# A change to a kernel

A Trainium2 kernel in Tile. Each change is traced through the code before it is run; then its result is given, and at the end why.

## The reference

~~~python
import jax, jax.numpy as jnp
from jax import lax
import numpy as np
D_MODEL = 2048
BATCH = 1
SEQ = 256
DEPTH = 1
D_A = D_MODEL
HGRN_HEAD_DIM = 128
N_HGRN_HEADS = D_A // HGRN_HEAD_DIM
D_B = D_MODEL
CONV_GROUP_DIM = 128
N_CONV_GROUPS = D_B // CONV_GROUP_DIM
CONV_WIDTH = 3
D_MIX = D_A + D_B
CHUNK = 64
PLE_DIM = 256
EPS = 1e-6
IN_SIZES = (D_A, D_A, D_A, D_A, D_A, D_B, D_B, D_B, D_B)
D_IN_TOTAL = sum(IN_SIZES)
IN_SPLITS = tuple(int(s) for s in np.cumsum(IN_SIZES)[:-1])
kernel_name = 'hymba_hgrn2_shortconv_bidir_encoder'
def _rmsnorm(x, w):
    xf = x.astype(jnp.float32)
    xf = xf * lax.rsqrt(jnp.mean(xf * xf, axis=-1, keepdims=True) + EPS)
    return (xf * w.astype(jnp.float32)).astype(x.dtype)
def _head_rmsnorm(o, w):
    b, s, _ = o.shape
    of = o.astype(jnp.float32).reshape(b, s, N_HGRN_HEADS, HGRN_HEAD_DIM)
    of = of * lax.rsqrt(jnp.mean(of * of, axis=-1, keepdims=True) + EPS)
    return (of.reshape(b, s, D_A) * w.astype(jnp.float32)).astype(o.dtype)
def _to_chunks(t):
    b, s, _ = t.shape
    return t.reshape(b, s // CHUNK, CHUNK, N_HGRN_HEADS, HGRN_HEAD_DIM).transpose(0, 3, 1, 2, 4)
def _from_chunks(t):
    b, h, n, c, d = t.shape
    return t.transpose(0, 2, 3, 1, 4).reshape(b, n * c, h * d)
def _gla_chunked(q, k, v, log_f):
    b = jnp.cumsum(log_f, axis=-2)
    b_mid = b[..., CHUNK // 2 - 1:CHUNK // 2, :]
    b_last = b[..., -1:, :]
    q_rel = q * jnp.exp(b - b_mid)
    k_rel = k * jnp.exp(b_mid - b)
    scores = jnp.einsum('bhntk,bhnsk->bhnts', q_rel, k_rel)
    mask = jnp.tril(jnp.ones((CHUNK, CHUNK), dtype=bool))
    scores = jnp.where(mask, scores, 0.0)
    o_intra = jnp.einsum('bhnts,bhnsv->bhntv', scores, v)
    q_in = q * jnp.exp(b)
    k_st = k * jnp.exp(b_last - b)
    kv = jnp.einsum('bhnsk,bhnsv->bhnkv', k_st, v)
    decay = jnp.exp(b_last[..., 0, :])
    def step(state, inp):
        d_n, kv_n = inp
        return d_n[..., None] * state + kv_n, state
    bsz, h = q.shape[0], q.shape[1]
    s0 = jnp.zeros((bsz, h, HGRN_HEAD_DIM, HGRN_HEAD_DIM), q.dtype)
    _, s_prev = lax.scan(step, s0, (jnp.moveaxis(decay, 2, 0), jnp.moveaxis(kv, 2, 0)))
    s_prev = jnp.moveaxis(s_prev, 0, 2)
    o_inter = jnp.einsum('bhntk,bhnkv->bhntv', q_in, s_prev)
    return o_intra + o_inter
def _hgrn2_direction(q, v, f_logit, lb, reverse):
    f = lb + (1.0 - lb) * jax.nn.sigmoid(f_logit)
    log_f = jnp.log(f)
    k = 1.0 - f
    if reverse:
        q, v, k, log_f = (jnp.flip(t, axis=1) for t in (q, v, k, log_f))
    o = _from_chunks(_gla_chunked(_to_chunks(q), _to_chunks(k), _to_chunks(v), _to_chunks(log_f)))
    if reverse:
        o = jnp.flip(o, axis=1)
    return o
def _hgrn2_bidirectional(q, v, f_fwd, f_bwd, lb):
    dt = q.dtype
    q32, v32 = q.astype(jnp.float32), v.astype(jnp.float32)
    o = (_hgrn2_direction(q32, v32, f_fwd.astype(jnp.float32), lb[0], False)
         + _hgrn2_direction(q32, v32, f_bwd.astype(jnp.float32), lb[1], True))
    return o.astype(dt)
def _short_conv(u, w):
    pad = CONV_WIDTH // 2
    return lax.conv_general_dilated(
        u, w[:, None, :].astype(u.dtype), window_strides=(1,), padding=((pad, pad),),
        dimension_numbers=('NWC', 'WIO', 'NWC'), feature_group_count=D_B)
def setup_inputs(seed: int = 0) -> dict:
    key = jax.random.key(seed)
    ks = jax.random.split(key, 13)
    nrm = jax.random.normal
    return {
        'x': nrm(ks[0], (BATCH, SEQ, D_MODEL), jnp.float32),
        'p': nrm(ks[1], (DEPTH, BATCH, SEQ, PLE_DIM), jnp.float32),
        'norm_w': 1.0 + 0.02 * nrm(ks[2], (DEPTH, D_MODEL), jnp.float32),
        'w_in': nrm(ks[3], (DEPTH, D_MODEL, D_IN_TOTAL), jnp.float32) * D_MODEL ** -0.5,
        'lb_theta': 0.1 * nrm(ks[4], (2, DEPTH + 1, D_A), jnp.float32),
        'hgrn_norm_w': 1.0 + 0.02 * nrm(ks[5], (DEPTH, D_A), jnp.float32),
        'conv_w': nrm(ks[6], (DEPTH, CONV_WIDTH, D_B), jnp.float32) * CONV_WIDTH ** -0.5,
        'conv_norm_w': 1.0 + 0.02 * nrm(ks[7], (DEPTH, D_B), jnp.float32),
        'w_out': nrm(ks[8], (DEPTH, D_MIX, D_MODEL), jnp.float32) * D_MIX ** -0.5,
        'w_ple': nrm(ks[9], (DEPTH, PLE_DIM, D_MODEL), jnp.float32) * PLE_DIM ** -0.5,
        'w_ple_gate': nrm(ks[10], (DEPTH, D_MODEL, D_MODEL), jnp.float32) * D_MODEL ** -0.5,
        'final_norm_w': 1.0 + 0.02 * nrm(ks[11], (D_MODEL,), jnp.float32),
    }
def reference(x, p, norm_w, w_in, lb_theta, hgrn_norm_w, conv_w, conv_norm_w,
              w_out, w_ple, w_ple_gate, final_norm_w):
    h = x
    lb_all = jnp.cumsum(jax.nn.softmax(lb_theta.astype(jnp.float32), axis=1), axis=1)
    for i in range(DEPTH):
        hn = _rmsnorm(h, norm_w[i])
        proj = hn @ w_in[i]
        q, v, f_fwd, f_bwd, z_a, b_gate, c_gate, h_b, z_b = jnp.split(proj, IN_SPLITS, axis=-1)
        o_a = _hgrn2_bidirectional(jax.nn.silu(q), v, f_fwd, f_bwd, lb_all[:, i])
        o_a = _head_rmsnorm(o_a, hgrn_norm_w[i]) * jax.nn.silu(z_a)
        y_b = b_gate * _short_conv(c_gate * h_b, conv_w[i])
        o_b = _rmsnorm(y_b, conv_norm_w[i]) * jax.nn.silu(z_b)
        h = h + jnp.concatenate([o_a, o_b], axis=-1) @ w_out[i]
        gate = jax.nn.sigmoid(h @ w_ple_gate[i])
        h = h + (p[i] @ w_ple[i]) * gate
    return _rmsnorm(h, final_norm_w)
_drawn_inputs = setup_inputs
def setup_inputs(seed=0):
    import zlib
    import numpy as np
    out = dict(_drawn_inputs(seed))
    spreads = {}
    factors = {'norm_w': 3.346,
     'lb_theta': 8.0,
     'hgrn_norm_w': 8.0,
     'conv_norm_w': 8.0,
     'final_norm_w': 2.913}
    for name, (base, spread) in spreads.items():
        noise = np.random.default_rng([zlib.crc32(name.encode()), seed]).standard_normal(out[name].shape)
        drawn = base * np.exp(spread * noise) if base else spread * noise
        out[name] = __import__('jax').numpy.asarray(drawn.astype(out[name].dtype))
    for name, factor in factors.items():
        out[name] = (out[name] * factor).astype(out[name].dtype)
    return out
~~~

## The kernel

This version passes the check below.

~~~python
from contextlib import ExitStack
import concourse.bass as bass
import concourse.tile as tile
from concourse import mybir
from concourse.masks import make_identity
from concourse._compat import with_exitstack
F32 = mybir.dt.float32
F32R = mybir.dt.float32r
U32 = mybir.dt.uint32
AF = mybir.ActivationFunctionType
ALU = mybir.AluOpType
PSUM = bass.MemoryType.PSUM
P = 128
D = 2048
T = 256
NKT = D // P
NH = 16
CH = 64
EPS = 1e-6
C_Q, C_V, C_FF, C_FB, C_ZA, C_BG, C_CG, C_HB, C_ZB = (D * i for i in range(9))
class Stream:
    def __init__(self, nc, rawp, splp, ahead):
        self.nc, self.rawp, self.splp, self.ahead = nc, rawp, splp, ahead
        self.todo = []
        self.raw = None
        self.where = []
        self.n_parts = 0
        self.parts = []
    def add(self, src, k, n, pieces=1, before=None):
        i = len(self.todo)
        self.todo.append((src, k, n, pieces, before))
        ids = [self.n_parts + h for h in range(k * n // 1024)]
        self.where += [(i, h) for h in range(len(ids))]
        self.n_parts += len(ids)
        return ids
    def ensure(self, upto):
        nc = self.nc
        while len(self.parts) <= min(upto, self.n_parts - 1):
            i = len(self.parts)
            j, h = self.where[i]
            src, k, n, pieces, before = self.todo[j]
            if h == 0:
                self.raw = self.rawp.tile([P, 2048], F32, tag="raw", name=f"raw{j}")
                dst = self.raw[:, : k * n].rearrange("p (k n) -> p k n", n=n)
                srcv = src.rearrange("(k p) n -> p k n", p=P)
                for q in range(pieces):
                    ks = slice(q * k // pieces, (q + 1) * k // pieces)
                    if before is not None:
                        before(q)
                    nc.sync.dma_start(dst[:, ks], srcv[:, ks])
            half = self.raw[:, h * 1024 : (h + 1) * 1024].rearrange("p (k n) -> p k n", n=n)
            part = self.splp.tile([P, 2048], F32R, tag="spl", name=f"spl{i}")
            v = part.rearrange("p (k s n) -> p k s n", s=2, n=n)
            nc.scalar.copy(out=v[:, :, 0, :], in_=half)
            nc.vector.tensor_tensor(out=v[:, :, 1, :], in0=half, in1=v[:, :, 0, :], op=ALU.subtract)
            self.parts.append(v)
    def get(self, i):
        self.ensure(i + self.ahead)
        return self.parts[i]
@with_exitstack
def tile_hymba_encoder(
    ctx: ExitStack,
    tc: tile.TileContext,
    x: bass.AP,
    p: bass.AP,
    norm_w: bass.AP,
    w_in: bass.AP,
    lb_theta: bass.AP,
    hgrn_norm_w: bass.AP,
    conv_w: bass.AP,
    conv_norm_w: bass.AP,
    w_out: bass.AP,
    w_ple: bass.AP,
    w_ple_gate: bass.AP,
    final_norm_w: bass.AP,
    out: bass.AP,
):
    nc = tc.nc
    act, dve, pool, pe = nc.scalar, nc.vector, nc.gpsimd, nc.tensor
    const = ctx.enter_context(tc.tile_pool(name="const", bufs=1))
    rawp = ctx.enter_context(tc.tile_pool(name="rawp", bufs=3))
    splp = ctx.enter_context(tc.tile_pool(name="splp", bufs=5))
    xsp = ctx.enter_context(tc.tile_pool(name="xsp", bufs=1))
    psg = ctx.enter_context(tc.tile_pool(name="psg", bufs=4, space=PSUM))
    psm = ctx.enter_context(tc.tile_pool(name="psm", bufs=1, space=PSUM))
    x2 = x[0].rearrange("(m p) d -> p m d", p=P)
    out2 = out[0].rearrange("(m p) d -> p m d", p=P)
    xctx = ExitStack()
    xp = xctx.enter_context(tc.tile_pool(name="xp", bufs=1, side="right"))
    xr = xp.tile([P, 2, D], F32, name="xr")
    def load_x(c):
        nc.sync.dma_start(xr[:, :, c * 512 : (c + 1) * 512], x2[:, :, c * 512 : (c + 1) * 512])
    nwr = const.tile([32, P], F32, name="nwr")
    dve.memset(nwr, 0.0)
    load_x(0)
    nc.scalar.dma_start(nwr[0:16], norm_w.rearrange("o (c p) -> (o c) p", p=P))
    ident = const.tile([P, P], F32, name="ident")
    make_identity(nc, ident)
    epst = const.tile([P, 1], F32, name="epst")
    pool.memset(epst, EPS)
    ones = const.tile([P, 1], F32, name="ones")
    pool.memset(ones, 1.0)
    vrow = const.tile([P, 2, P], F32, name="vrow")
    pool.memset(vrow, 0.0)
    nc.gpsimd.dma_start(vrow[16:32, 0, :], hgrn_norm_w.rearrange("o (c p) -> (o c) p", p=P))
    nc.gpsimd.dma_start(vrow[32:48, 0, :], conv_norm_w.rearrange("o (c p) -> (o c) p", p=P))
    nc.gpsimd.dma_start(vrow[48:96, 0, :], conv_w.rearrange("o j (c p) -> (o j c) p", p=P))
    nc.gpsimd.dma_start(vrow[0:64, 1, :], lb_theta.rearrange("d j (c p) -> (d j c) p", p=P))
    nps = psm.tile([P, 512], F32, tag="o", name="nps")
    nw = const.tile([P, 32], F32, name="nw")
    pe.transpose(nps[:, :32], nwr, ident[0:32, 0:32])
    dve.tensor_copy(nw, nps[:, :32])
    vcol = const.tile([P, 2, P], F32, name="vcol")
    hgw = vcol[:, 0, 16:32]
    cnw = vcol[:, 0, 32:48]
    cvw = vcol[:, 0, 48:96]
    th = vcol[:, 1, 0:64].rearrange("p (d j c) -> p d j c", d=2, j=2)
    mx = const.tile([P, 2, 16], F32, name="mx")
    et = const.tile([P, 2, 2, 16], F32, name="et")
    esum = const.tile([P, 2, 16], F32, name="esum")
    lb = const.tile([P, 2, 16], F32, name="lb")
    oml = const.tile([P, 2, 16], F32, name="oml")
    noml = const.tile([P, 2, 16], F32, name="noml")
    def vectors():
        vps = psm.tile([P, 512], F32, tag="o", name="vps")
        for j in range(2):
            pe.transpose(vps[:, j * P : (j + 1) * P], vrow[:, j, :], ident)
        dve.tensor_copy(vcol.rearrange("p a b -> p (a b)"), vps[:, :256])
        dve.tensor_tensor(out=mx, in0=th[:, :, 0, :], in1=th[:, :, 1, :], op=ALU.max)
        for j in range(2):
            dve.tensor_tensor(out=et[:, :, j, :], in0=th[:, :, j, :], in1=mx, op=ALU.subtract)
        act.activation(et.rearrange("p a b c -> p (a b c)"), et.rearrange("p a b c -> p (a b c)"), AF.Exp)
        dve.tensor_tensor(out=esum, in0=et[:, :, 0, :], in1=et[:, :, 1, :], op=ALU.add)
        dve.reciprocal(out=esum, in_=esum)
        dve.tensor_tensor(out=lb, in0=et[:, :, 0, :], in1=esum, op=ALU.mult)
        dve.tensor_scalar(lb, lb, 2.0**-63, None, op0=ALU.max)
        dve.tensor_tensor(out=oml, in0=et[:, :, 1, :], in1=esum, op=ALU.mult)
        dve.tensor_scalar(noml, oml, -1.0, None, op0=ALU.mult)
    smask = const.tile([P, T], F32, name="smask")
    pool.memset(smask, 1.0)
    pool.memset(smask.rearrange("p (c t) -> p c t", t=CH)[:, :, 0:1], 0.0)
    tri = const.tile([P, 4, P], F32, name="tri")
    pool.memset(tri, 1.0)
    for j in range(4):
        sgn = 1 if j < 2 else -1
        pool.affine_select(
            out=tri[:, j, :], in_=tri[:, j, :], compare_op=ALU.is_ge, fill=0.0, base=0,
            pattern=[[sgn, P]], channel_multiplier=-sgn,
        )
    scm = [const.tile([P, 4, P], F32, name=f"scm{j}") for j in range(2)]
    for t in scm:
        pool.memset(t, 0.0)
    scps = psm.tile([P, 4, P], F32, tag="sc", name="scps")
    dve.memset(scps, 0.0)
    ws = Stream(nc, rawp, splp, 3)
    def add_block256(c0):
        ids = []
        for h in range(2):
            before = None
            if not ws.todo:
                before = lambda q: load_x(1) if q else None
            elif len(ws.todo) == 1:
                before = lambda q: load_x(2 + q)
            ids += ws.add(
                w_in[0, h * 1024 : (h + 1) * 1024, c0 : c0 + 256], 8, 256, 2 if before else 1, before
            )
        return ids
    def add_block512(w, nk, c0):
        ids = []
        for h in range(nk // 4):
            ids += ws.add(w[h * 512 : (h + 1) * 512, c0 : c0 + 512], 4, 512)
        return ids
    blocks = {}
    for i in range(8):
        for c in (C_FF, C_FB, C_Q, C_ZA, C_V):
            blocks[c, i] = add_block256(c + 256 * i)
    for i in range(8):
        for c in (C_CG, C_HB, C_BG, C_ZB):
            blocks[c, i] = add_block256(c + 256 * i)
    oblocks = [add_block512(w_out[0], 32, 512 * j) for j in range(4)]
    gblocks, pblocks = [], []
    for j in range(4):
        pblocks.append(ws.add(w_ple[0, :, 512 * j : 512 * (j + 1)], 2, 512))
        gblocks.append(add_block512(w_ple_gate[0], 16, 512 * j))
    pend = []
    now = [0]
    def at(dt, fn):
        pend.append((now[0] + dt, len(pend), fn))
    def tick():
        now[0] += 1
        due = sorted(e for e in pend if e[0] <= now[0])
        for e in due:
            pend.remove(e)
        for e in due:
            e[2]()
    xs = xsp.tile([P, NKT, 2, T], F32R, tag="act", name="xs")
    def x_chunk(c):
        for kk in (2 * c, 2 * c + 1):
            tp = psm.tile([P, 2, T], F32, tag=("tr", "kv")[kk % 2], name=f"xt{kk}")
            for k in range(2):
                kt = 2 * kk + k
                for m in range(2):
                    pe.transpose(tp[:, k, m * P : (m + 1) * P], xr[:, m, kt * P : (kt + 1) * P], ident)
            for k in range(2):
                kt = 2 * kk + k
                act.activation(xs[:, kt, 0, :], tp[:, k, :], AF.Copy, scale=nw[:, kt : kt + 1])
                dve.scalar_tensor_tensor(
                    out=xs[:, kt, 1, :], in0=tp[:, k, :], scalar=nw[:, kt : kt + 1],
                    in1=xs[:, kt, 0, :], op0=ALU.mult, op1=ALU.subtract,
                )
    rx = const.tile([P, 2], F32, name="rx")
    rbc = const.tile([P, T], F32, name="rbc")
    rbc2 = const.tile([P, T], F32, name="rbc2")
    def x_norms():
        ss8 = const.tile([P, 2, 4], F32, name="ss8")
        junk = xp.tile([P, 512], F32, name="xjunk")
        junk2 = xp.tile([P, 512], F32, name="xjunk2")
        for c in range(4):
            cs = slice(c * 512, (c + 1) * 512)
            act.activation(junk, xr[:, 0, cs], AF.Square, accum_out=ss8[:, 0, c : c + 1])
            dve.scalar_tensor_tensor(
                out=junk2, in0=xr[:, 1, cs], scalar=1.0, in1=xr[:, 1, cs], op0=ALU.mult, op1=ALU.mult,
                accum_out=ss8[:, 1, c : c + 1],
            )
        dve.tensor_reduce(out=rx, in_=ss8, op=ALU.add, axis=mybir.AxisListType.X)
        act.activation(rx, rx, AF.Sqrt, bias=epst, scale=1.0 / D)
        dve.reciprocal(out=rx, in_=rx)
        rps = psm.tile([P, 512], F32, tag="o", name="rps")
        for m in range(2):
            rw = xp.tile([P, P], F32, name=f"rw{m}")
            dve.tensor_copy(rw, rx[:, m : m + 1].broadcast_to([P, P]))
            pe.matmul(rps[:, m * P : (m + 1) * P], lhsT=rw, rhs=ident, start=True, stop=True)
        dve.tensor_copy(rbc, rps[:, :T])
        dve.tensor_tensor(out=rbc2, in0=rbc, in1=rbc, op=ALU.mult)
    def gemm_in(c, i, token_major):
        acc = [psg.tile([P, 2, T], F32, tag="g", name=f"a{c}_{i}_{m}") for m in range(2)]
        ids = blocks[c, i]
        for g in range(4):
            if (c, i) == (C_FF, 0):
                x_chunk(g)
            w = ws.get(ids[g])
            for k in range(4):
                kt = 4 * g + k
                for m in range(2):
                    a = acc[m].rearrange("p a b -> p (a b)")
                    if token_major:
                        lh, ll = xs[:, kt, 0, m * P : (m + 1) * P], xs[:, kt, 1, m * P : (m + 1) * P]
                        rf, rh = w[:, k, :, :].rearrange("p s n -> p (s n)"), w[:, k, 0, :]
                    else:
                        lh, ll = w[:, k, 0, m * P : (m + 1) * P], w[:, k, 1, m * P : (m + 1) * P]
                        rf, rh = xs[:, kt, :, :].rearrange("p s n -> p (s n)"), xs[:, kt, 0, :]
                    if kt == 0:
                        pe.matmul(a, lhsT=lh, rhs=rf, start=True, stop=False)
                        pe.matmul(a[:, :T], lhsT=ll, rhs=rh, start=False, stop=False)
                    else:
                        pe.matmul(a[:, :T], lhsT=ll, rhs=rh, start=False, stop=False)
                        pe.matmul(a, lhsT=lh, rhs=rf, start=False, stop=(kt == NKT - 1))
                tick()
        return acc
    def evac(acc, dst, tmpp, token_major=False):
        for m in range(2):
            r = tmpp.tile([P, T], F32, tag="r", name="r", bufs=3)
            if token_major:
                act.activation(r, acc[m][:, 1, :], AF.Copy, scale=rx[:, m : m + 1])
                dve.scalar_tensor_tensor(
                    out=dst(m), in0=acc[m][:, 0, :], scalar=rx[:, m : m + 1], in1=r, op0=ALU.mult, op1=ALU.add
                )
            else:
                act.copy(out=r, in_=acc[m][:, 1, :])
                dve.tensor_tensor(out=dst(m), in0=acc[m][:, 0, :], in1=r, op=ALU.add)
    def by_norms(t, r, n):
        pool.tensor_tensor(out=t, in0=t, in1=r.unsqueeze(1).broadcast_to([P, n, T]), op=ALU.mult)
    def c64(t):
        return t.rearrange("p h (c t) -> p h c t", t=CH)
    def finish_pair(i, ogz, ss):
        rs = ap_.tile([P, 4], F32, tag="rs", name=f"rs{i}", bufs=2)
        act.activation(rs, ss, AF.Sqrt, bias=epst, scale=1.0 / P)
        dve.reciprocal(out=rs, in_=rs)
        for m in range(2):
            for h in range(2):
                dve.tensor_scalar(
                    ogz[:, m, h, :], ogz[:, m, h, :], rs[:, 2 * m + h : 2 * m + h + 1], None, op0=ALU.mult
                )
        def s5(h):
            hd = 2 * i + h
            tp = psm.tile([P, 512], F32, tag="tr", name=f"ogt{hd}")
            for m in range(2):
                pe.transpose(tp[:, m * P : (m + 1) * P], ogz[:, m, h, :], ident)
            act.activation(mixa[:, hd, 0, :], tp[:, :T], AF.Copy, scale=hgw[:, hd : hd + 1])
            dve.scalar_tensor_tensor(
                out=mixa[:, hd, 1, :], in0=tp[:, :T], scalar=hgw[:, hd : hd + 1],
                in1=mixa[:, hd, 0, :], op0=ALU.mult, op1=ALU.subtract,
            )
        for h in range(2):
            at(16 + 8 * h, lambda h=h: s5(h))
    last_pair = [None]
    gx = const.tile([P, 2, 2, 5], F32, name="gx")
    pool.memset(gx, 0.0)
    def mix_pair(i, xf, qt, zt, vt):
        by_norms(xf.rearrange("p a b t -> p (a b) t"), rbc, 4)
        by_norms(qt, rbc, 2)
        act.activation(xf.rearrange("p a b c -> p (a b c)"), xf.rearrange("p a b c -> p (a b c)"), AF.Sigmoid)
        for n, t in (("q", qt), ("z", zt)):
            sg = ap_.tile([P, 2, T], F32, tag="sg", name=f"s{n}{i}")
            act.activation(sg, t, AF.Sigmoid)
            pool.tensor_tensor(out=t, in0=t, in1=sg, op=ALU.mult)
        lf = ap_.tile([P, 2, 2, T], F32, tag="lf", name=f"lf{i}")
        for d in range(2):
            for h in range(2):
                hd = 2 * i + h
                act.activation(
                    lf[:, d, h, :], xf[:, d, h, :], AF.Ln,
                    bias=lb[:, d, hd : hd + 1], scale=oml[:, d, hd : hd + 1],
                )
                dve.tensor_scalar(
                    xf[:, d, h, :], xf[:, d, h, :], noml[:, d, hd : hd + 1], oml[:, d, hd : hd + 1],
                    op0=ALU.mult, op1=ALU.add,
                )
        if last_pair[0] is not None:
            last_pair[0]()
        pf = ap_.tile([P, 2, 2, T], F32, tag="pf", name=f"pf{i}")
        dd = ap_.tile([P, 2, 2, T], F32, tag="dd", name=f"dd{i}")
        pv = [pf[:, d] for d in range(2)]
        dv = [dd[:, d] for d in range(2)]
        lfl = lf.rearrange("p a b c -> p (a b c)")
        for h in range(2):
            dve.tensor_tensor_scan(
                out=pv[0][:, h, :], data0=smask, data1=lf[:, 0, h, :], initial=0.0, op0=ALU.mult, op1=ALU.add
            )
            o = (2 + h) * T - 1
            dve.tensor_tensor_scan(
                out=pv[1][:, h, :], data0=lfl[:, o : o + T], data1=smask, initial=0.0, op0=ALU.add, op1=ALU.mult
            )
        pf4, pb4, df4, db4 = c64(pv[0]), c64(pv[1]), c64(dv[0]), c64(dv[1])
        lb4 = c64(lf[:, 1])
        for h in range(2):
            dve.tensor_tensor(
                out=df4[:, h], in0=pf4[:, h], in1=pf4[:, h, :, 31:32].broadcast_to([P, 4, CH]), op=ALU.subtract
            )
            dve.tensor_tensor(
                out=db4[:, h], in0=pb4[:, h, :, 32:33].broadcast_to([P, 4, CH]), in1=pb4[:, h], op=ALU.subtract
            )
        ge = ap_.tile([P, 2, 2, 5], F32, tag="ge", name=f"ge{i}", bufs=2)
        gf, gb = gx[:, 0, :, 1:4], gx[:, 1, :, 1:4]
        dve.tensor_tensor(out=gf, in0=df4[:, :, 0:3, 63], in1=pf4[:, :, 1:4, 31], op=ALU.add)
        dve.tensor_tensor(out=gb, in0=pb4[:, :, 1:4, 32], in1=lb4[:, :, 0:3, 63], op=ALU.add)
        dve.tensor_tensor(out=gb, in0=gb, in1=db4[:, :, 0:3, 63], op=ALU.subtract)
        act.activation(ge.rearrange("p a b c -> p (a b c)"), gx.rearrange("p a b c -> p (a b c)"), AF.Exp)
        for d in range(2):
            act.activation(pv[d], dv[d], AF.Exp)
            act.activation(dv[d], dv[d], AF.Exp, scale=-1.0)
            dve.tensor_tensor(out=dv[d], in0=xf[:, d], in1=dv[d], op=ALU.mult)
            dve.tensor_tensor(out=pv[d], in0=qt, in1=pv[d], op=ALU.mult)
        qr, kr = pf, dd
        kc = ap_.tile([P, 2, 2, P], F32, tag="kc", name=f"kc{i}")
        qc = ap_.tile([P, 2, 2, P], F32, tag="qc", name=f"qc{i}")
        for dst, src, d, half in ((kc, kr, 0, 0), (qc, qr, 0, 1), (kc, kr, 1, 1), (qc, qr, 1, 0)):
            g = ge[:, d, :, 1 - half : 5 - half : 3]
            pool.tensor_tensor(
                out=c64(dst[:, d]), in0=c64(src[:, d, :, half * P : (half + 1) * P]),
                in1=g.unsqueeze(3).broadcast_to([P, 2, 2, CH]), op=ALU.mult,
            )
        ogz = ap_.tile([P, 2, 2, P], F32, tag="ogz", name=f"ogz{i}", bufs=2)
        ss = ap_.tile([P, 4], F32, tag="ss", name=f"ss{i}", bufs=2)
        st = {}
        def s1(h):
            tp = psm.tile([P, 512], F32, tag="tr", name=f"kt{i}_{h}")
            for d in range(2):
                pe.transpose(tp[:, d * P : (d + 1) * P], kc[:, d, h, :], ident)
            ktile = ap_.tile([P, 2, P], F32, tag="kt", name=f"kts{i}_{h}")
            act.copy(out=ktile.rearrange("p a b -> p (a b)"), in_=tp[:, : 2 * P])
            st["kt", h] = ktile
        def s2(h):
            for hf in range(2):
                for d in range(2):
                    c0, c1 = 2 * hf, 2 * hf + 1
                    first, second = (c0, c1) if d == 0 else (c1, c0)
                    sc = scps[:, 2 * d + hf, :]
                    def mm(lhsT, s0, n, rhs, t0, w):
                        pe.matmul(sc[s0 : s0 + n, t0 : t0 + w], lhsT=lhsT, rhs=rhs, start=True, stop=True)
                    def diag(c, kt, ko, more):
                        e, l = (0, 32) if d == 0 else (32, 0)
                        o = CH * (c - c0)
                        q = qr[:, d, h, CH * c : CH * c + CH]
                        if more:
                            q = qc[:, d, h, :]
                            ql = q[:, 32:128] if d == 0 else q[:, 0:96]
                            mm(kt[:, ko + e : ko + e + 32], o + e, 32, q, 0, 128)
                            mm(kt[:, ko + l : ko + l + 32], o + l, 32, ql, 32 if d == 0 else 0, 96)
                        else:
                            mm(kt[:, ko + e : ko + e + 32], o + e, 32, q, o, 64)
                            mm(kt[:, ko + l : ko + l + 32], o + l, 32, q[:, l : l + 32], o + l, 32)
                    leaves = hf == d
                    if leaves:
                        of = CH * (first - c0)
                        mm(kc[:, d, h, of : of + CH], of, 64, qr[:, d, h, CH * second : CH * second + CH],
                           CH * (second - c0), 64)
                    diag(first, kr[:, d, h, :], CH * first, not leaves)
                    diag(second, kr[:, d, h, :], CH * second, False)
            sm = scm[h]
            dve.copy_predicated(sm, tri.bitcast(U32), scps)
            s = ap_.tile([P, 2, P], F32, tag="s", name=f"s{i}_{h}", bufs=2)
            pool.tensor_tensor(out=s, in0=sm[:, 0:2, :], in1=sm[:, 2:4, :], op=ALU.add)
            st["s", h] = s
        def s3(h):
            kv = psm.tile([P, 512], F32, tag="kv", name=f"kv{i}_{h}")
            for d in range(2):
                pe.matmul(
                    kv[:, d * P : (d + 1) * P], lhsT=st["kt", h][:, d, :], rhs=vt[:, d, h * P : (h + 1) * P],
                    start=True, stop=True,
                )
            sv = ap_.tile([P, 2, P], F32, tag="sv", name=f"sv{i}_{h}")
            dve.tensor_tensor(
                out=sv, in0=kv[:, : 2 * P].rearrange("p (d v) -> p d v", d=2),
                in1=ge[:, :, h, 2:3].broadcast_to([P, 2, P]), op=ALU.mult,
            )
            st["sv", h] = sv
        def s4(h):
            o = psm.tile([P, 512], F32, tag="o", name=f"o{i}_{h}")
            for m in range(2):
                om = o[:, m * P : (m + 1) * P]
                pe.matmul(om, lhsT=st["s", h][:, m, :], rhs=vt[:, m, h * P : (h + 1) * P], start=True, stop=False)
                pe.matmul(om, lhsT=qc[:, 1 - m, h, :], rhs=st["sv", h][:, 1 - m, :], start=False, stop=True)
            junk = ap_.tile([P, P], F32, tag="jk", name=f"jk{i}_{h}")
            for m in range(2):
                act.activation(
                    junk, o[:, m * P : (m + 1) * P], AF.Square, accum_out=ss[:, 2 * m + h : 2 * m + h + 1]
                )
            dve.tensor_tensor(
                out=ogz[:, :, h, :], in0=o[:, : 2 * P].rearrange("p (m v) -> p m v", m=2),
                in1=zt[:, :, h * P : (h + 1) * P], op=ALU.mult,
            )
        base = 20
        for h in range(2):
            at(base + 14 * h, lambda h=h: s1(h))
            at(base + 14 * h + 2, lambda h=h: s2(h))
            at(base + 14 * h + 6, lambda h=h: s3(h))
            at(base + 14 * h + 12, lambda h=h: s4(h))
        last_pair[0] = lambda: finish_pair(i, ogz, ss)
    acc0 = gemm_in(C_FF, 0, False)
    x_norms()
    vectors()
    xctx.close()
    mctx = ExitStack()
    mixp = mctx.enter_context(tc.tile_pool(name="mixp", bufs=1, side="right", reuse_waits="tile"))
    mixa = mixp.tile([P, NH, 2, T], F32R, name="mixa")
    actx = ExitStack()
    ap_ = actx.enter_context(tc.tile_pool(name="ap", bufs=1, side="right", reuse_waits="tile"))
    for i in range(8):
        xf = ap_.tile([P, 2, 2, T], F32, tag="xf", name=f"xf{i}", bufs=2)
        evac(acc0 if i == 0 else gemm_in(C_FF, i, False), lambda m: xf[:, 0, m, :], ap_)
        evac(gemm_in(C_FB, i, False), lambda m: xf[:, 1, m, :], ap_)
        qt = ap_.tile([P, 2, T], F32, tag="qt", name=f"qt{i}")
        evac(gemm_in(C_Q, i, False), lambda m: qt[:, m, :], ap_)
        zt = ap_.tile([P, 2, T], F32, tag="zt", name=f"zt{i}")
        evac(gemm_in(C_ZA, i, True), lambda m: zt[:, m, :], ap_, True)
        vt = ap_.tile([P, 2, T], F32, tag="vt", name=f"vt{i}")
        mix_pair(i, xf, qt, zt, vt)
        evac(gemm_in(C_V, i, True), lambda m: vt[:, m, :], ap_, True)
    mixb = None
    if True:
        bctx = ExitStack()
        ctmp = bctx.enter_context(tc.tile_pool(name="ctmp", bufs=1, side="left"))
        ub = [ctmp.tile([P, 2, T + 2], F32, name=f"ub{j}") for j in range(2)]
        for t in ub:
            pool.memset(t, 0.0)
        ysum = ctmp.tile([P, 2, T], F32, name="ysum")
        pool.memset(ysum, 0.0)
        for i in range(8):
            cg = ctmp.tile([P, 2, T], F32, tag="cg", name=f"cg{i}", bufs=2)
            evac(gemm_in(C_CG, i, False), lambda m: cg[:, m, :], ctmp)
            hb = ctmp.tile([P, 2, T], F32, tag="hb", name=f"hb{i}", bufs=2)
            evac(gemm_in(C_HB, i, False), lambda m: hb[:, m, :], ctmp)
            if i == 0:
                last_pair[0]()
            u = ub[i % 2]
            by_norms(cg, rbc2, 2)
            pool.tensor_tensor(out=u[:, :, 1 : T + 1], in0=cg, in1=hb, op=ALU.mult)
            for m in range(2):
                ct = 2 * i + m
                dve.tensor_scalar(cg[:, m, :], u[:, m, 0:T], cvw[:, ct : ct + 1], None, op0=ALU.mult)
                for j in (1, 2):
                    dve.scalar_tensor_tensor(
                        out=cg[:, m, :], in0=u[:, m, j : j + T], scalar=cvw[:, 16 * j + ct : 16 * j + ct + 1],
                        in1=cg[:, m, :], op0=ALU.mult, op1=ALU.add,
                    )
            evac(gemm_in(C_BG, i, False), lambda m: hb[:, m, :], ctmp)
            pool.tensor_tensor(out=cg, in0=cg, in1=hb, op=ALU.mult)
            y2 = ctmp.tile([P, 2, T], F32, tag="y2", name=f"y2_{i}")
            act.activation(y2, cg, AF.Square)
            pool.tensor_tensor(out=ysum, in0=ysum, in1=y2, op=ALU.add)
            evac(gemm_in(C_ZB, i, False), lambda m: hb[:, m, :], ctmp)
            by_norms(hb, rbc, 2)
            sz = ctmp.tile([P, 2, T], F32, tag="szb", name=f"szb{i}")
            act.activation(sz, hb, AF.Sigmoid)
            for m in range(2):
                ct = 2 * i + m
                dve.scalar_tensor_tensor(
                    out=hb[:, m, :], in0=hb[:, m, :], scalar=cnw[:, ct : ct + 1], in1=sz[:, m, :],
                    op0=ALU.mult, op1=ALU.mult,
                )
            pool.tensor_tensor(out=cg, in0=cg, in1=hb, op=ALU.mult)
            if i == 0:
                assert not pend
                actx.close()
                bp = mctx.enter_context(tc.tile_pool(name="bp", bufs=1, side="right", reuse_waits="tile"))
                mixb = bp.tile([P, NH, 2, T], F32R, name="mixb")
            act.copy(out=mixb[:, 2 * i : 2 * i + 2, 0, :], in_=cg)
            dve.tensor_tensor(
                out=mixb[:, 2 * i : 2 * i + 2, 1, :], in0=cg, in1=mixb[:, 2 * i : 2 * i + 2, 0, :], op=ALU.subtract
            )
        rb = const.tile([P, 2], F32, name="rb")
        def norm_b():
            rp = psm.tile([P, 512], F32, tag="kv", name="rp")
            for m in range(2):
                for h in range(2):
                    pe.matmul(
                        rp[:, m : m + 1], lhsT=ysum[:, h, m * P : (m + 1) * P], rhs=ones,
                        start=(h == 0), stop=(h == 1),
                    )
            dve.tensor_tensor(out=rb, in0=rp[:, 0:2], in1=rx, op=ALU.mult)
            dve.tensor_tensor(out=rb, in0=rb, in1=rx, op=ALU.mult)
            act.activation(rb, rb, AF.Sqrt, bias=epst, scale=1.0 / D)
            dve.reciprocal(out=rb, in_=rb)
            dve.tensor_tensor(out=rb, in0=rb, in1=rx, op=ALU.mult)
        at(4, norm_b)
    for _ in range(6):
        tick()
    assert not pend, pend
    bctx.close()
    hp = ctx.enter_context(tc.tile_pool(name="hp", bufs=1, side="left", reuse_waits="tile"))
    hh = hp.tile([P, 2, D], F32, name="hh")
    nc.scalar.dma_start(hh, x2)
    ht = xsp.tile([P, NKT, 2, T], F32R, tag="act", name="ht")
    def gemm_tok(acc, ids, lhs, start, stop):
        kt = 0
        n = len(ids) * 2
        for g in ids:
            w = ws.get(g)
            for k in range(2):
                for m in range(2):
                    lh, ll = lhs(kt, 0)[:, m * P : (m + 1) * P], lhs(kt, 1)[:, m * P : (m + 1) * P]
                    pe.matmul(acc[m], lhsT=lh, rhs=w[:, k, 0, :], start=(start and kt == 0), stop=False)
                    pe.matmul(acc[m], lhsT=lh, rhs=w[:, k, 1, :], start=False, stop=False)
                    pe.matmul(acc[m], lhsT=ll, rhs=w[:, k, 0, :], start=False, stop=(stop and kt == n - 1))
                tick()
                kt += 1
    pr = hp.tile([P, 2, T], F32, name="pr")
    nc.scalar.dma_start(pr, p[0, 0].rearrange("(m p) d -> p m d", p=P))
    pt = hp.tile([P, 2, 2, T], F32R, name="pt")
    tp = psm.tile([P, 512], F32, tag="tr", name="ptp")
    for k in range(2):
        for m in range(2):
            pe.transpose(tp[:, k * T + m * P : k * T + (m + 1) * P], pr[:, m, k * P : (k + 1) * P], ident)
    tpv = tp.rearrange("p (k t) -> p k t", k=2)
    act.copy(out=pt[:, :, 0, :], in_=tpv)
    dve.tensor_tensor(out=pt[:, :, 1, :], in0=tpv, in1=pt[:, :, 0, :], op=ALU.subtract)
    def h_transposed(j, kk):
        tp = psm.tile([P, 512], F32, tag="tr" if kk == 0 else "kv", name=f"ht{j}_{kk}")
        for k in range(2):
            kt = 4 * j + 2 * kk + k
            for m in range(2):
                pe.transpose(tp[:, k * T + m * P : k * T + (m + 1) * P], hh[:, m, kt * P : (kt + 1) * P], ident)
        kt = 4 * j + 2 * kk
        tpv = tp.rearrange("p (k t) -> p k t", k=2)
        act.copy(out=ht[:, kt : kt + 2, 0, :], in_=tpv)
        dve.tensor_tensor(out=ht[:, kt : kt + 2, 1, :], in0=tpv, in1=ht[:, kt : kt + 2, 0, :], op=ALU.subtract)
    for j in range(4):
        cs = slice(512 * j, 512 * (j + 1))
        pa = [psg.tile([P, 512], F32, tag="g", name=f"pa{j}_{m}") for m in range(2)]
        gemm_tok(pa, oblocks[j][:8], lambda kt, s: mixa[:, kt, s, :], True, True)
        for m in range(2):
            dve.tensor_tensor(out=hh[:, m, cs], in0=pa[m], in1=hh[:, m, cs], op=ALU.add)
        pb = [psg.tile([P, 512], F32, tag="g", name=f"pb{j}_{m}") for m in range(2)]
        gemm_tok(pb, oblocks[j][8:], lambda kt, s: mixb[:, kt, s, :], True, True)
        for m in range(2):
            dve.scalar_tensor_tensor(
                out=hh[:, m, cs], in0=pb[m], scalar=rb[:, m : m + 1], in1=hh[:, m, cs], op0=ALU.mult, op1=ALU.add
            )
        for kk in range(2):
            at(2 + kk, lambda j=j, kk=kk: h_transposed(j, kk))
    mctx.close()
    gp = ctx.enter_context(tc.tile_pool(name="gp", bufs=1, side="right", reuse_waits="tile"))
    fw = gp.tile([P, D], F32, name="fw")
    nc.scalar.dma_start(fw, final_norm_w.rearrange("(o d) -> o d", o=1).broadcast_to([P, D]))
    ssf = const.tile([P, 2, 4], F32, name="ssf")
    for j in range(4):
        cs = slice(512 * j, 512 * (j + 1))
        pp = [psm.tile([P, 512], F32, tag=("o", "sc")[m], name=f"pp{j}_{m}") for m in range(2)]
        gemm_tok(pp, pblocks[j], lambda kt, s: pt[:, kt, s, :], True, True)
        pl = []
        for m in range(2):
            t = gp.tile([P, 512], F32, tag="pl", name=f"pl{j}_{m}", bufs=4)
            act.copy(out=t, in_=pp[m])
            pl.append(t)
        pg = [psg.tile([P, 512], F32, tag="g", name=f"pg{j}_{m}") for m in range(2)]
        gemm_tok(pg, gblocks[j], lambda kt, s: ht[:, kt, s, :], True, True)
        for m in range(2):
            gt = gp.tile([P, 512], F32, tag="gt", name=f"gt{j}_{m}", bufs=2)
            act.activation(gt, pg[m], AF.Sigmoid)
            dve.tensor_tensor(out=gt, in0=gt, in1=pl[m], op=ALU.mult)
            dve.tensor_tensor(out=hh[:, m, cs], in0=gt, in1=hh[:, m, cs], op=ALU.add)
            act.activation(gt, hh[:, m, cs], AF.Square, accum_out=ssf[:, m, j : j + 1])
            pool.tensor_tensor(out=hh[:, m, cs], in0=hh[:, m, cs], in1=fw[:, cs], op=ALU.mult)
    rf = const.tile([P, 2], F32, name="rf")
    dve.tensor_reduce(out=rf, in_=ssf, op=ALU.add, axis=mybir.AxisListType.X)
    act.activation(rf, rf, AF.Sqrt, bias=epst, scale=1.0 / D)
    dve.reciprocal(out=rf, in_=rf)
    for q in range(2):
        cs = slice(1024 * q, 1024 * (q + 1))
        dve.tensor_scalar(hh[:, 0, cs], hh[:, 0, cs], rf[:, 0:1], None, op0=ALU.mult)
        act.mul(hh[:, 1, cs], hh[:, 1, cs], rf[:, 1:2])
        nc.sync.dma_start(out2[:, 0, cs], hh[:, 0, cs])
        nc.scalar.dma_start(out2[:, 1, cs], hh[:, 1, cs])
_INS = ['x', 'p', 'norm_w', 'w_in', 'lb_theta', 'hgrn_norm_w', 'conv_w', 'conv_norm_w',
        'w_out', 'w_ple', 'w_ple_gate', 'final_norm_w']
_OUTS = [((1, 256, 2048), 'float32')]
def kernel(**inputs):
    import numpy as _np
    import concourse.bacc as _bacc
    import concourse.tile as _tile
    from concourse import mybir as _mybir
    from concourse.bass_utils import run_bass_kernel_spmd as _run
    nc = _bacc.Bacc("TRN2", target_bir_lowering=False, num_devices=1)
    arrays, args = {}, []
    for name in _INS:
        a = _np.ascontiguousarray(inputs[name])
        arrays[f"in_{name}_dram"] = a
        args.append(nc.dram_tensor(f"in_{name}_dram", a.shape, _mybir.dt.from_np(a.dtype), kind="ExternalInput").ap())
    for i, (shape, dtype) in enumerate(_OUTS):
        dt = _mybir.dt.from_np(_np.dtype(dtype))
        args.append(nc.dram_tensor(f"out_{i}_dram", shape, dt, kind="ExternalOutput").ap())
    with _tile.TileContext(nc) as tc:
        tile_hymba_encoder(tc, *args)
    r = _run(nc, [arrays], core_ids=[0])
    return r.results[0]["out_0_dram"]
~~~

## The check

Each version is built for the chip and then run in the instruction-level simulator with its race detector on. The run must end, and the outputs must be finite and agree with the reference within bounds. A version can fail by a data race, a semaphore race, a deadlock, NaN or inf, wrong values, a read of memory that it has not written, or a refusal by the build. The simulator fills memory that was never written with NaN and refuses most reads of bytes that still belong to an earlier tile. Tile gives a tile its slot at its first write; tiles of one tag take their slots in the order in which the code first writes them, while other ready work may be reordered; a deadlock over slots is found when the kernel is built.

## Change 1, to the kernel above

~~~diff
--- before.py
+++ after.py
@@ -22,7 +22,7 @@
     def __init__(self, nc, rawp, splp, ahead):
         self.nc, self.rawp, self.splp, self.ahead = nc, rawp, splp, ahead
         self.todo = []
-        self.raw = None
+        self.raws = {}
         self.where = []
         self.n_parts = 0
         self.parts = []
@@ -33,26 +33,33 @@
         self.where += [(i, h) for h in range(len(ids))]
         self.n_parts += len(ids)
         return ids
+    def load(self, j):
+        src, k, n, pieces, before = self.todo[j]
+        raw = self.raws[j] = self.rawp.tile([P, 2048], F32, tag="raw", name=f"raw{j}")
+        dst = raw[:, : k * n].rearrange("p (k n) -> p k n", n=n)
+        srcv = src.rearrange("(k p) n -> p k n", p=P)
+        for q in range(pieces):
+            ks = slice(q * k // pieces, (q + 1) * k // pieces)
+            if before is not None:
+                before(q)
+            self.nc.sync.dma_start(dst[:, ks], srcv[:, ks])
     def ensure(self, upto):
         nc = self.nc
         while len(self.parts) <= min(upto, self.n_parts - 1):
             i = len(self.parts)
             j, h = self.where[i]
-            src, k, n, pieces, before = self.todo[j]
-            if h == 0:
-                self.raw = self.rawp.tile([P, 2048], F32, tag="raw", name=f"raw{j}")
-                dst = self.raw[:, : k * n].rearrange("p (k n) -> p k n", n=n)
-                srcv = src.rearrange("(k p) n -> p k n", p=P)
-                for q in range(pieces):
-                    ks = slice(q * k // pieces, (q + 1) * k // pieces)
-                    if before is not None:
-                        before(q)
-                    nc.sync.dma_start(dst[:, ks], srcv[:, ks])
-            half = self.raw[:, h * 1024 : (h + 1) * 1024].rearrange("p (k n) -> p k n", n=n)
+            _, k, n, pieces, _ = self.todo[j]
+            if j not in self.raws:
+                self.load(j)
+            half = self.raws[j][:, h * 1024 : (h + 1) * 1024].rearrange("p (k n) -> p k n", n=n)
             part = self.splp.tile([P, 2048], F32R, tag="spl", name=f"spl{i}")
             v = part.rearrange("p (k s n) -> p k s n", s=2, n=n)
-            nc.scalar.copy(out=v[:, :, 0, :], in_=half)
-            nc.vector.tensor_tensor(out=v[:, :, 1, :], in0=half, in1=v[:, :, 0, :], op=ALU.subtract)
+            kp = 1024 // n
+            step = max(1, min(kp, k // pieces))
+            for q in range(0, kp, step):
+                r, hi, lo = half[:, q : q + step], v[:, q : q + step, 0, :], v[:, q : q + step, 1, :]
+                nc.scalar.copy(out=hi, in_=r)
+                nc.vector.tensor_tensor(out=lo, in0=r, in1=hi, op=ALU.subtract)
             self.parts.append(v)
     def get(self, i):
         self.ensure(i + self.ahead)
@@ -88,12 +95,17 @@
     xctx = ExitStack()
     xp = xctx.enter_context(tc.tile_pool(name="xp", bufs=1, side="right"))
     xr = xp.tile([P, 2, D], F32, name="xr")
-    def load_x(c):
-        nc.sync.dma_start(xr[:, :, c * 512 : (c + 1) * 512], x2[:, :, c * 512 : (c + 1) * 512])
+    def load_x(c0, c1):
+        nc.sync.dma_start(xr[:, :, c0:c1], x2[:, :, c0:c1])
+    load_x(0, 256)
     nwr = const.tile([32, P], F32, name="nwr")
-    dve.memset(nwr, 0.0)
-    load_x(0)
-    nc.scalar.dma_start(nwr[0:16], norm_w.rearrange("o (c p) -> (o c) p", p=P))
+    pool.memset(nwr, 0.0)
+    nc.gpsimd.dma_start(nwr[0:16], norm_w.rearrange("o (c p) -> (o c) p", p=P))
+    wz = const.tile([P, P], F32, name="wz")
+    dve.memset(wz, 0.0)
+    wps = psg.tile([P, 512], F32, tag="g", name="wps")
+    for _ in range(8):
+        pe.matmul(wps[:, :P], lhsT=wz, rhs=wz, start=True, stop=True)
     ident = const.tile([P, P], F32, name="ident")
     make_identity(nc, ident)
     epst = const.tile([P, 1], F32, name="epst")
@@ -156,14 +168,12 @@
     def add_block256(c0):
         ids = []
         for h in range(2):
-            before = None
+            pieces, before = 1, None
             if not ws.todo:
-                before = lambda q: load_x(1) if q else None
+                pieces, before = 4, lambda q: q in (1, 2) and load_x(*((256, 512), (512, 1024))[q - 1])
             elif len(ws.todo) == 1:
-                before = lambda q: load_x(2 + q)
-            ids += ws.add(
-                w_in[0, h * 1024 : (h + 1) * 1024, c0 : c0 + 256], 8, 256, 2 if before else 1, before
-            )
+                pieces, before = 2, lambda q: load_x(1024 + 512 * q, 1536 + 512 * q)
+            ids += ws.add(w_in[0, h * 1024 : (h + 1) * 1024, c0 : c0 + 256], 8, 256, pieces, before)
         return ids
     def add_block512(w, nk, c0):
         ids = []
@@ -179,9 +189,14 @@
             blocks[c, i] = add_block256(c + 256 * i)
     oblocks = [add_block512(w_out[0], 32, 512 * j) for j in range(4)]
     gblocks, pblocks = [], []
-    for j in range(4):
-        pblocks.append(ws.add(w_ple[0, :, 512 * j : 512 * (j + 1)], 2, 512))
-        gblocks.append(add_block512(w_ple_gate[0], 16, 512 * j))
+    gcols = ((0, 512), (512, 512), (1024, 512), (1536, 256), (1792, 256))
+    for c0, n in gcols:
+        if c0 % 512 == 0:
+            pblocks.append(ws.add(w_ple[0, :, c0 : c0 + 512], 2, 512))
+        if n == 512:
+            gblocks.append(add_block512(w_ple_gate[0], 16, c0))
+        else:
+            gblocks.append(sum((ws.add(w_ple_gate[0, h * 1024 : (h + 1) * 1024, c0 : c0 + n], 8, n) for h in range(2)), []))
     pend = []
     now = [0]
     def at(dt, fn):
@@ -238,7 +253,10 @@
         for g in range(4):
             if (c, i) == (C_FF, 0):
                 x_chunk(g)
-            w = ws.get(ids[g])
+                ws.ensure(ids[g])
+                w = ws.parts[ids[g]]
+            else:
+                w = ws.get(ids[g])
             for k in range(4):
                 kt = 4 * g + k
                 for m in range(2):
@@ -437,6 +455,8 @@
             at(base + 14 * h + 6, lambda h=h: s3(h))
             at(base + 14 * h + 12, lambda h=h: s4(h))
         last_pair[0] = lambda: finish_pair(i, ogz, ss)
+    for j in range(2):
+        ws.load(j)
     acc0 = gemm_in(C_FF, 0, False)
     x_norms()
     vectors()
@@ -532,19 +552,18 @@
     hh = hp.tile([P, 2, D], F32, name="hh")
     nc.scalar.dma_start(hh, x2)
     ht = xsp.tile([P, NKT, 2, T], F32R, tag="act", name="ht")
-    def gemm_tok(acc, ids, lhs, start, stop):
-        kt = 0
-        n = len(ids) * 2
-        for g in ids:
-            w = ws.get(g)
-            for k in range(2):
-                for m in range(2):
-                    lh, ll = lhs(kt, 0)[:, m * P : (m + 1) * P], lhs(kt, 1)[:, m * P : (m + 1) * P]
-                    pe.matmul(acc[m], lhsT=lh, rhs=w[:, k, 0, :], start=(start and kt == 0), stop=False)
-                    pe.matmul(acc[m], lhsT=lh, rhs=w[:, k, 1, :], start=False, stop=False)
-                    pe.matmul(acc[m], lhsT=ll, rhs=w[:, k, 0, :], start=False, stop=(stop and kt == n - 1))
-                tick()
-                kt += 1
+    def gemm_tok(acc, ids, lhs, n, ms=(0, 1)):
+        kp = 1024 // n
+        nk = len(ids) * kp
+        for kt in range(nk):
+            w = ws.get(ids[kt // kp])
+            k = kt % kp
+            for m in ms:
+                lh, ll = lhs(kt, 0)[:, m * P : (m + 1) * P], lhs(kt, 1)[:, m * P : (m + 1) * P]
+                pe.matmul(acc[m], lhsT=lh, rhs=w[:, k, 0, :], start=(kt == 0), stop=False)
+                pe.matmul(acc[m], lhsT=lh, rhs=w[:, k, 1, :], start=False, stop=False)
+                pe.matmul(acc[m], lhsT=ll, rhs=w[:, k, 0, :], start=False, stop=(kt == nk - 1))
+            tick()
     pr = hp.tile([P, 2, T], F32, name="pr")
     nc.scalar.dma_start(pr, p[0, 0].rearrange("(m p) d -> p m d", p=P))
     pt = hp.tile([P, 2, 2, T], F32R, name="pt")
@@ -568,11 +587,11 @@
     for j in range(4):
         cs = slice(512 * j, 512 * (j + 1))
         pa = [psg.tile([P, 512], F32, tag="g", name=f"pa{j}_{m}") for m in range(2)]
-        gemm_tok(pa, oblocks[j][:8], lambda kt, s: mixa[:, kt, s, :], True, True)
+        gemm_tok(pa, oblocks[j][:8], lambda kt, s: mixa[:, kt, s, :], 512)
         for m in range(2):
             dve.tensor_tensor(out=hh[:, m, cs], in0=pa[m], in1=hh[:, m, cs], op=ALU.add)
         pb = [psg.tile([P, 512], F32, tag="g", name=f"pb{j}_{m}") for m in range(2)]
-        gemm_tok(pb, oblocks[j][8:], lambda kt, s: mixb[:, kt, s, :], True, True)
+        gemm_tok(pb, oblocks[j][8:], lambda kt, s: mixb[:, kt, s, :], 512)
         for m in range(2):
             dve.scalar_tensor_tensor(
                 out=hh[:, m, cs], in0=pb[m], scalar=rb[:, m : m + 1], in1=hh[:, m, cs], op0=ALU.mult, op1=ALU.add
@@ -583,35 +602,51 @@
     gp = ctx.enter_context(tc.tile_pool(name="gp", bufs=1, side="right", reuse_waits="tile"))
     fw = gp.tile([P, D], F32, name="fw")
     nc.scalar.dma_start(fw, final_norm_w.rearrange("(o d) -> o d", o=1).broadcast_to([P, D]))
-    ssf = const.tile([P, 2, 4], F32, name="ssf")
-    for j in range(4):
-        cs = slice(512 * j, 512 * (j + 1))
-        pp = [psm.tile([P, 512], F32, tag=("o", "sc")[m], name=f"pp{j}_{m}") for m in range(2)]
-        gemm_tok(pp, pblocks[j], lambda kt, s: pt[:, kt, s, :], True, True)
-        pl = []
-        for m in range(2):
-            t = gp.tile([P, 512], F32, tag="pl", name=f"pl{j}_{m}", bufs=4)
-            act.copy(out=t, in_=pp[m])
-            pl.append(t)
-        pg = [psg.tile([P, 512], F32, tag="g", name=f"pg{j}_{m}") for m in range(2)]
-        gemm_tok(pg, gblocks[j], lambda kt, s: ht[:, kt, s, :], True, True)
-        for m in range(2):
-            gt = gp.tile([P, 512], F32, tag="gt", name=f"gt{j}_{m}", bufs=2)
-            act.activation(gt, pg[m], AF.Sigmoid)
-            dve.tensor_tensor(out=gt, in0=gt, in1=pl[m], op=ALU.mult)
-            dve.tensor_tensor(out=hh[:, m, cs], in0=gt, in1=hh[:, m, cs], op=ALU.add)
-            act.activation(gt, hh[:, m, cs], AF.Square, accum_out=ssf[:, m, j : j + 1])
-            pool.tensor_tensor(out=hh[:, m, cs], in0=hh[:, m, cs], in1=fw[:, cs], op=ALU.mult)
+    ssf = const.tile([P, 2, 5], F32, name="ssf")
     rf = const.tile([P, 2], F32, name="rf")
-    dve.tensor_reduce(out=rf, in_=ssf, op=ALU.add, axis=mybir.AxisListType.X)
-    act.activation(rf, rf, AF.Sqrt, bias=epst, scale=1.0 / D)
-    dve.reciprocal(out=rf, in_=rf)
-    for q in range(2):
-        cs = slice(1024 * q, 1024 * (q + 1))
-        dve.tensor_scalar(hh[:, 0, cs], hh[:, 0, cs], rf[:, 0:1], None, op0=ALU.mult)
-        act.mul(hh[:, 1, cs], hh[:, 1, cs], rf[:, 1:2])
-        nc.sync.dma_start(out2[:, 0, cs], hh[:, 0, cs])
-        nc.scalar.dma_start(out2[:, 1, cs], hh[:, 1, cs])
+    dummy = const.tile([P, 1], F32, name="dummy")
+    def gated(j, m, cs, pg, pl):
+        n = cs.stop - cs.start
+        gt = gp.tile([P, 512], F32, tag="gt", name=f"gt{j}_{m}", bufs=2)
+        act.activation(gt[:, :n], pg, AF.Sigmoid)
+        last = gt
+        dve.tensor_tensor(out=gt[:, :n], in0=gt[:, :n], in1=pl, op=ALU.mult)
+        dve.tensor_tensor(out=hh[:, m, cs], in0=gt[:, :n], in1=hh[:, m, cs], op=ALU.add)
+        act.activation(gt[:, :n], hh[:, m, cs], AF.Square, accum_out=ssf[:, m, j : j + 1])
+        pool.tensor_tensor(out=hh[:, m, cs], in0=hh[:, m, cs], in1=fw[:, cs], op=ALU.mult)
+    def finish(m):
+        r = rf[:, m : m + 1]
+        dve.tensor_reduce(out=r, in_=ssf[:, m, :], op=ALU.add, axis=mybir.AxisListType.X)
+        act.activation(r, r, AF.Sqrt, bias=epst, scale=1.0 / D)
+        dve.reciprocal(out=r, in_=r)
+        for q, (c0, c1) in enumerate(((0, 640), (640, 1152), (1152, 1792), (1792, 2048))):
+            cs = slice(c0, c1)
+            if q % 2 == 0:
+                dve.tensor_scalar(hh[:, m, cs], hh[:, m, cs], r, None, op0=ALU.mult)
+            else:
+                act.mul(hh[:, m, cs], hh[:, m, cs], r)
+            (nc.sync if q % 2 == 0 else nc.scalar).dma_start(out2[:, m, cs], hh[:, m, cs])
+    for j, (c0, n) in enumerate(gcols):
+        cs = slice(c0, c0 + n)
+        if c0 % 512 == 0:
+            pp = [psm.tile([P, 512], F32, tag=("o", "sc")[m], name=f"pp{j}_{m}") for m in range(2)]
+            gemm_tok(pp, pblocks[c0 // 512], lambda kt, s: pt[:, kt, s, :], 512)
+            pl = []
+            for m in range(2):
+                t = gp.tile([P, 512], F32, tag="pl", name=f"pl{j}_{m}", bufs=4)
+                act.copy(out=t, in_=pp[m])
+                pl.append(t)
+        pg = [psg.tile([P, 512], F32, tag="g", name=f"pg{j}_{m}")[:, :n] for m in range(2)]
+        po = slice(c0 % 512, c0 % 512 + n)
+        if j < len(gcols) - 1:
+            gemm_tok(pg, gblocks[j], lambda kt, s: ht[:, kt, s, :], n)
+            for m in range(2):
+                gated(j, m, cs, pg[m], pl[m][:, po])
+        else:
+            for m in range(2):
+                gemm_tok(pg, gblocks[j], lambda kt, s: ht[:, kt, s, :], n, (m,))
+                gated(j, m, cs, pg[m], pl[m][:, po])
+                finish(m)
 _INS = ['x', 'p', 'norm_w', 'w_in', 'lb_theta', 'hgrn_norm_w', 'conv_w', 'conv_norm_w',
         'w_out', 'w_ple', 'w_ple_gate', 'final_norm_w']
 _OUTS = [((1, 256, 2048), 'float32')]
~~~

### Trace

**Step 1. The diff in order.**
- `Stream`: `self.raw` becomes the dict `self.raws`. `load(j)` issues the DMAs, and `ensure` splits each half into `step`-sized copies and subtractions. Tags are `raw` (3 slots) and `spl` (5 slots).
- Head: `load_x(c0, c1)` takes columns. `nwr` is filled from the gpsimd queue. New `wz` (512 B), and `wps` in tag `g` takes 8 matmuls.
- `add_block256`: pieces are 4, 2, then 1, with new x ranges.
- `gcols`: five gate blocks, the last two 256 wide.
- `gemm_in`: block (C_FF, 0) uses `ensure(ids[g])` with no lookahead.
- `ws.load(0)` and `ws.load(1)` run before the first gemm.
- `gemm_tok`: takes width `n` and `ms`.
- Tail: `ssf` is [P,2,5]. New `dummy`, `gated`, `finish(m)`, `pg` sliced to `n`, and four output ranges per m.

**Step 2. Is all of xr written before it is read?** The head loads 0:256. `load(0)` runs q=0..3: q=0 gives False, q=1 loads 256:512, q=2 loads 512:1024, q=3 gives False. `load(1)` loads 1024:1536 at q=0 and 1536:2048 at q=1. The union is 0:2048. Both calls precede `gemm_in(C_FF, 0, False)`, so `x_chunk(0)` (columns 0:512) through `x_chunk(3)` (1536:2048) and `x_norms` come after their writers in the code. Tile then tracks the read-after-write.

**Step 3. Raw pieces and steps.** For j=0, k=8, n=256, pieces=4: DMA slices are k 0:2, 2:4, 4:6, 6:8. In `ensure`, kp=4 and step=min(4,2)=2, so q=0,2 covers 4. For j=1, step=min(4,4)=4. For j=2 onward, step=4. For n=512, k=4: kp=2, step=2. For w_ple, k=2: one part, kp=2, step=2. Every part has all 2048 columns written, hi and lo. The raw view stays `h * 1024 : (h + 1) * 1024`.

**Step 4. Can raw or spl slots deadlock?** raw0 and raw1 fill two of three slots. raw2 is first written when part 4 is made and takes the third. raw3, at part 6, waits for raw0, whose readers (parts 0 and 1) came earlier. Splits: FF block 0 makes parts 0,1,2,3, one per g. The first get of C_FB is get(4), which ensures 4..7: part 4 takes the fifth slot, and 5,6,7 wait for parts 0,1,2, whose matmuls are already in the code. A middle trip: get(i) makes i+3, which needs i-2 released, and i-2 is finished before get(i). No cycle.

**Step 5. The warm-up matmuls.** `wz` is [128,128] F32, zeroed by DVE, and serves as both operands; the output is 128 fp32 columns of one bank, legal for TensorE. Each has start=True, and nothing reads `wps`. Does it use up a bank? psg has 4 slots and psm has tags o, sc, tr, kv: 8 banks, unchanged. `wps` takes one g slot, acc0 takes two more, and a later accumulator reuses its slot after the matmuls. TensorE matmuls complete in program order, as the Trainium skill's TensorE page says, and no reader waits on `wps`.

**Step 6. nwr.** `pool.memset(nwr, 0.0)` covers 32 rows, then the gpsimd DMA writes rows 0:16. Both are tracked accesses of a Tile tile, so the overwrite waits. The transpose reads all 32 rows, 16 zero and 16 loaded. No byte is unwritten.

**Step 7. SBUF space at the tightest point,** when ctmp opens with ap still open. Rounding to 32 B:
- const: about 13632 before; plus wz 512, ssf 32 and at most 32 for `dummy`, 14208.
- rawp 24576, splp 40960, xsp 32768. Left subtotal 112512.
- mixp 32768.
- ap: xf 8192, r 3072, qt/zt/vt/sg 8192, lf/pf/dd 12288, ge 192, kc/qc 4096, ogz 4096, ss 64, kt 1024, s 2048, sv 1024, jk 512, rs 64 = 44864.
- ctmp: ub 4160, ysum 2048, cg 4096, hb 4096, y2 2048, szb 2048, r 3072 = 21568.

The sum is 211712 B. The Trainium skill's SBUF page gives about 208 KiB usable, about 212,800 B, leaving about 1,100. It fits, though with a small margin. Later, 112512 + mix 65536 + hp 22528 = 200576, also inside.

**Step 8. Gate block order.** Adds run ple0, gate0, ple1, gate1, ple2, gate2, ple3 (c0=1536), gate3 (256 wide), gate4 (c0=1792, and 1792 % 512 = 256, so no ple). Consumption matches: `pblocks[c0 // 512]` has index 0..3. Narrow blocks add k=8, n=256 twice: 4 ids, kp=4, nk=16, so start is at kt=0 and stop at kt=15. For 512: 8 ids, kp=2, nk=16. `oblocks[j][:8]` gives 16 and `[8:]` gives 16. w_ple: one id, nk=2.

**Step 9. The last block walks its ids twice.** Could m=1 read a recycled split? Its ids are a..a+3 with a+3 = n_parts-1. `min(upto, self.n_parts - 1)` stops further parts, so the five slots hold a-1..a+3 and none is rewritten. Closed.

**Step 10. Ticks.** Each kt ticks once, as before. `h_transposed(3, 0)` falls at tick 2, the end of ple0, and `(3, 1)` at tick 3, after gate kt=0. They write ht[12:14] and ht[14:16], read at kt 12 onward, and they precede any `gated` change of hh. The order holds.

**Step 11. gated and finish.** For j=3, `po` is 0:256; for j=4, 256:512 of the same `pl` tiles, which no later `pl` displaces. `gt` rotates over 2 slots with its readers already emitted. GpSimd touches only hh and fw, both SBUF. `ssf[:, m, 0..4]` is fully written before `finish(m)`, and the widths 512·3+256·2 = 2048 sum every column once. Square reads hh before the fw multiply. The output ranges 0:640, 640:1152, 1152:1792 and 1792:2048 cover 2048. `pg` for m=0 and m=1 are separate bank tiles, so `gated(…, 0, …)` reading one while TensorE writes the other does not collide.

**Step 12. Leftovers.** `dummy` is never written or read, and `last` is unused. No printed line shows an untouched tile being rejected.

**Step 13. Weighing.** No step reached a fault. The riskiest new access is the second pass over the last gate block's splits, closed by `min(upto, self.n_parts - 1)` with five slots. Residual doubt lies in the margin of about 1,100 B and the untouched `dummy`. The forecast is that the version passes.

Verdict before the run: it passes the check (chance of passing: 90 in 100).

### Result

The version passed the check.

## Why change 1 passed

A near version produced NaN or inf:

~~~text
NonfiniteError: xt1_150 has 32768 nan elements, 100%
~~~

From that version to this one:

~~~diff
--- before.py
+++ after.py
@@ -23,5 +23,5 @@
         self.nc, self.rawp, self.splp, self.ahead = nc, rawp, splp, ahead
         self.todo = []
-        self.raw = None
+        self.raws = {}
         self.where = []
         self.n_parts = 0
@@ -34,4 +34,14 @@
         self.n_parts += len(ids)
         return ids
+    def load(self, j):
+        src, k, n, pieces, before = self.todo[j]
+        raw = self.raws[j] = self.rawp.tile([P, 2048], F32, tag="raw", name=f"raw{j}")
+        dst = raw[:, : k * n].rearrange("p (k n) -> p k n", n=n)
+        srcv = src.rearrange("(k p) n -> p k n", p=P)
+        for q in range(pieces):
+            ks = slice(q * k // pieces, (q + 1) * k // pieces)
+            if before is not None:
+                before(q)
+            self.nc.sync.dma_start(dst[:, ks], srcv[:, ks])
     def ensure(self, upto):
         nc = self.nc
@@ -39,15 +49,8 @@
             i = len(self.parts)
             j, h = self.where[i]
-            src, k, n, pieces, before = self.todo[j]
-            if h == 0:
-                self.raw = self.rawp.tile([P, 2048], F32, tag="raw", name=f"raw{j}")
-                dst = self.raw[:, : k * n].rearrange("p (k n) -> p k n", n=n)
-                srcv = src.rearrange("(k p) n -> p k n", p=P)
-                for q in range(pieces):
-                    ks = slice(q * k // pieces, (q + 1) * k // pieces)
-                    if before is not None:
-                        before(q)
-                    nc.sync.dma_start(dst[:, ks], srcv[:, ks])
-            half = self.raw[:, h * 1024 : (h + 1) * 1024].rearrange("p (k n) -> p k n", n=n)
+            _, k, n, pieces, _ = self.todo[j]
+            if j not in self.raws:
+                self.load(j)
+            half = self.raws[j][:, h * 1024 : (h + 1) * 1024].rearrange("p (k n) -> p k n", n=n)
             part = self.splp.tile([P, 2048], F32R, tag="spl", name=f"spl{i}")
             v = part.rearrange("p (k s n) -> p k s n", s=2, n=n)
@@ -251,5 +254,8 @@
             if (c, i) == (C_FF, 0):
                 x_chunk(g)
-            w = ws.get(ids[g])
+                ws.ensure(ids[g])
+                w = ws.parts[ids[g]]
+            else:
+                w = ws.get(ids[g])
             for k in range(4):
                 kt = 4 * g + k
@@ -450,4 +456,6 @@
             at(base + 14 * h + 12, lambda h=h: s4(h))
         last_pair[0] = lambda: finish_pair(i, ogz, ss)
+    for j in range(2):
+        ws.load(j)
     acc0 = gemm_in(C_FF, 0, False)
     x_norms()
~~~

The fragile point is the order of `x_chunk(g)` and the DMAs that fill `xr`. In `gemm_in`, `x_chunk(g)` stands before the call that creates weight parts, while most of `xr` is loaded by `before(q)` callbacks inside the weight loads. Only `load_x(0, 256)` is issued at the head. `x_chunk(0)` transposes columns 0:512, and its second tile, `xt1`, uses 256:512.

Tile orders a read after writes already in the code, so the DMA of 256:512 must be emitted first. The lines `for j in range(2):` / `ws.load(j)` ahead of `acc0 = gemm_in(C_FF, 0, False)` do this. They issue the loads of 256:512, 512:1024, 1024:1536 and 1536:2048.

The near version lacks them. Its callbacks first run in `ws.get(ids[0])`, after `x_chunk(0)`. `xt0` is safe, but `xt1` transposes unwritten bytes, and the message names `xt1_150` with 32768 NaN elements, 128 × 256, one `tp[:, k, :]` operand. The order of the calls comes from the code, the NaN fill from the check's statement. The kernel before the change was safe because `load_x(0)` covered 0:512, and `get(ids[0])`, looking ahead to part 3, loaded the rest before `x_chunk(1)`.

The preload also supports the switch to `ws.ensure(ids[g])`: without it, raw tile 1 and its x columns would be requested only at g=2, after `x_chunk(2)` (not run).

On a chip. No chip run of this version is shown, and a pass in the simulator leaves that open.

The trace in hindsight. The forecast was right. Step 2 decided it: it listed every `load_x` range, found the union 0:2048, and placed both `ws.load` calls before `gemm_in(C_FF, 0, False)`. The sums in step 7 recount to 211712 and 200576 bytes, and the slot, part and tick counts in steps 4, 8, 9 and 10 hold. Step 13 named the second pass over the last gate block's splits as the riskiest access, while the near run points to the `xr` columns of step 2. The pass settles both open doubts for the build and simulator: the margin of about 1,100 bytes and the untouched `dummy`.

To carry over. When loads ride as callbacks inside another stream's lazy loading, and the head load is narrowed or the lookahead removed, list the column ranges issued in code order before each reader; a reader emitted before its DMA gets no dependency on it.
